# A change to a kernel

A Trainium2 kernel in Tile. Each change is traced through the code before it is run; then its result is given, and at the end why.

## The inputs

From the reference program:

~~~python
D_MODEL = 1024
BATCH = 1
SEQ = 2048
DEPTH = 2
DEC_BATCH = 8
DEC_SEQ = 4
PAST_LEN = 2048
PAGE_SIZE = 128
D_MIX = D_MODEL
HEAD_DIM = 64
ATT_WIDTH = D_MIX // 2
ATT_HEADS = ATT_WIDTH // HEAD_DIM
ATT_KV_HEADS = ATT_HEADS // 4
GROUP = ATT_HEADS // ATT_KV_HEADS
KV_WIDTH = ATT_KV_HEADS * HEAD_DIM
WINDOW = 128
ROPE_DIM = HEAD_DIM // 4
ROPE_THETA = 500000.0
DN_DK = 128
DN_DV = 128
DN_WIDTH = D_MIX - ATT_WIDTH
DN_HEADS = DN_WIDTH // DN_DV
DN_CONV_CH = DN_HEADS * (2 * DN_DK + DN_DV)
CONV_W = 4
CHUNK = 64
N_IN = 2 * ATT_WIDTH + 2 * KV_WIDTH + DN_CONV_CH + DN_WIDTH + 2 * DN_HEADS
EPS = 1e-6
kernel_name = 'hybrid_swa_sink_gated_delta_step'
F32 = jnp.float32
_drawn_inputs = setup_inputs
def setup_inputs(seed: int = 0) -> dict:
    key = jax.random.key(seed)
    ks = jax.random.split(key, 20)
    wb = min(WINDOW, PAST_LEN)
    nrm = jax.random.normal
    x_prompt = nrm(ks[0], (BATCH, SEQ, D_MODEL), F32)
    x_sample = nrm(ks[1], (DEC_BATCH, DEC_SEQ, D_MODEL), F32)
    cache_win_k = nrm(ks[2], (DEPTH, DEC_BATCH, wb, ATT_KV_HEADS, HEAD_DIM), F32)
    cache_win_v = nrm(ks[3], (DEPTH, DEC_BATCH, wb, ATT_KV_HEADS, HEAD_DIM), F32)
    state_conv = nrm(ks[4], (DEPTH, DEC_BATCH, CONV_W - 1, DN_CONV_CH), F32)
    state_delta = 0.1 * nrm(ks[5], (DEPTH, DEC_BATCH, DN_HEADS, DN_DK, DN_DV), F32)
    norm_g = 1.0 + 0.02 * nrm(ks[6], (DEPTH, D_MODEL), F32)
    w_in = nrm(ks[7], (DEPTH, D_MODEL, N_IN), F32) * (D_MODEL ** -0.5)
    q_norm_g = 1.0 + 0.02 * nrm(ks[8], (DEPTH, HEAD_DIM), F32)
    k_norm_g = 1.0 + 0.02 * nrm(ks[9], (DEPTH, HEAD_DIM), F32)
    sinks = 0.5 * nrm(ks[10], (DEPTH, ATT_HEADS), F32)
    conv_w = nrm(ks[11], (DEPTH, CONV_W, DN_CONV_CH), F32) * (CONV_W ** -0.5)
    a_log = jnp.log(jax.random.uniform(ks[12], (DEPTH, DN_HEADS), F32, 1.0, 16.0))
    dt = jnp.exp(jax.random.uniform(ks[13], (DEPTH, DN_HEADS), F32, math.log(1e-3), math.log(1e-1)))
    dt_bias = dt + jnp.log(-jnp.expm1(-dt))
    dn_norm_g = 1.0 + 0.02 * nrm(ks[14], (DEPTH, DN_DV), F32)
    w_out = nrm(ks[15], (DEPTH, D_MIX, D_MODEL), F32) * (D_MIX ** -0.5)
    return {'x_prompt': x_prompt, 'x_sample': x_sample, 'cache_win_k': cache_win_k,
            'cache_win_v': cache_win_v, 'state_conv': state_conv, 'state_delta': state_delta,
            'norm_g': norm_g, 'w_in': w_in, 'q_norm_g': q_norm_g, 'k_norm_g': k_norm_g,
            'sinks': sinks, 'conv_w': conv_w, 'a_log': a_log, 'dt_bias': dt_bias,
            'dn_norm_g': dn_norm_g, 'w_out': w_out}
def setup_inputs(seed=0):
    import zlib
    import numpy as np
    out = dict(_drawn_inputs(seed))
    spreads = {}
    factors = {'q_norm_g': 32.147, 'sinks': 200.0, 'dn_norm_g': 5.034}
    for name, (base, spread) in spreads.items():
        noise = np.random.default_rng([zlib.crc32(name.encode()), seed]).standard_normal(out[name].shape)
        drawn = base * np.exp(spread * noise) if base else spread * noise
        out[name] = __import__('jax').numpy.asarray(drawn.astype(out[name].dtype))
    for name, factor in factors.items():
        out[name] = (out[name] * factor).astype(out[name].dtype)
    return out
~~~

## The kernel

This version passes the check below. Parts that the changes do not touch are left out, as marked.

~~~python
from contextlib import ExitStack, nullcontext
from types import SimpleNamespace
import numpy as np
import concourse.bass as bass
import concourse.tile as tile
from concourse import mybir
from concourse._compat import with_exitstack
F32 = mybir.dt.float32
F32R = mybir.dt.float32r
BF16 = mybir.dt.bfloat16
I32 = mybir.dt.int32
AF = mybir.ActivationFunctionType
ALU = mybir.AluOpType
AX = mybir.AxisListType
P = 128
D = 1024
SEQ = 2048
DEPTH = 2
NB_S = 8
LS = 4
TS = NB_S * LS
PAST = 2048
HD = 64
WIN = 128
DC = 1536
EPS = 1e-6
T = 512
NG = SEQ // T
NT = T // P
W0C = 264
NEG = -1.0e30
LOG1P_C = [1.0 / (2 * n + 1) for n in range(8)]
BLOCKS = [(True, 0), (True, 1), (False, 0), (True, 2), (True, 3), (True, 4), (True, 5), (False, 1), (True, 6), (True, 7)]
Z_KQV = (W0C, W0C + 1024, W0C + 1536)
Z_AQ, Z_DG, Z_AG = W0C + 512, W0C + 2048, W0C + 2560
C_ID, C_U, C_SU, C_SL = 0, 128, 256, 384
C_END = 512
W = dict(k1=8, pre0=13, pre1=19, q0=18, q1=27, ir0=20, ir1=((32,) + (27,) * 3), iv0=(36, 31, 31, 31), iv1=(41, 36, 36, 36), att0=24, att1=47,
         qk0=29, qk1=35, sc0=(41,) * 4, sc1=52, sa0=-4, sa1=12, sp0=8, sp1=24, sh=(57, 66, 75, 84), shl=11, sx0=24, sx1=40, wla=4, wraw=3, xn0=2, xn1=8,
         md0=53, md1=55, ma0=45)
R3 = 3 * TS
S_COS, S_SIN, S_U, S_B, S_TRI, S_STR, S_BM = 0, 16, 32, 128, 224, 256, 288
S_END = 296
def _constants():
# ... lines 45 to 50 left out
    tri = np.where(i[:, None] <= i[None, :], 0.0, NEG)
    half = 8
    inv = np.power(np.float32(500000.0), -np.arange(half, dtype=np.float32) / np.float32(half)).astype(np.float32)
    def tables(pos):
        ang = pos.astype(np.float32)[:, None] * inv[None, :]
        co, si = np.cos(ang), np.sin(ang)
        return np.concatenate([co, co], 1), np.concatenate([-si, si], 1)
# ... lines 58 to 89 left out
def run(gen):
    while True:
        try:
            next(gen)
        except StopIteration as e:
            return e.value
class Tasks:
    def __init__(self):
        self.t = []
        self.at = 0
    def add(self, gen, n, s, e):
        self.t.append([gen, n, s, e, 0])
    def step(self):
        self.at += 1
        for x in self.t:
            gen, n, s, e, done = x
            if self.at > s:
                want = n if self.at >= e else n * (self.at - s) // (e - s)
                while x[4] < want:
                    next(gen, None)
                    x[4] += 1
                if self.at >= e:
                    for _ in gen:
                        pass
        self.t = [x for x in self.t if self.at < x[3]]
@with_exitstack
def hybrid_kernel(ctx, tc, a):
    nc = tc.nc
    V, A, G, PE = nc.vector, nc.scalar, nc.gpsimd, nc.tensor
    def pool(name, bufs=1, space=None):
        kw = {} if space is None else {"space": space}
        return ctx.enter_context(tc.tile_pool(name=name, bufs=bufs, **kw))
    cp = pool("cp")
    lp = pool("lp")
    tp_ = pool("tp")
    gp = pool("gp")
    wp = pool("wp")
    wk = pool("wk")
    f4p = pool("f4p")
    f2p = pool("f2p")
    sm = pool("sm", 2)
    dr = pool("dr", 1, bass.MemoryType.DRAM)
    ps_mm = pool("ps_mm", 4, bass.MemoryType.PSUM)
    ps_x = pool("ps_x", 4, bass.MemoryType.PSUM)
    def f4(shape, dt=F32, name="f4"):
        return f4p.tile(shape, dt, tag="f4", name=name, bufs=5)
    def f2(shape, dt=F32, name="f2"):
        return f2p.tile(shape, dt, tag="f2", name=name, bufs=9)
    def g8(shape, name):
        return gp.tile(shape, F32, tag="g8", name=name, bufs=3)
    def mmt(shape):
        return ps_mm.tile(shape, F32, tag="mm", name="mm")
    def xt_(shape):
        return ps_x.tile(shape, F32, tag="x", name="px")
    def smt(shape, nm, bufs=2):
        return sm.tile(shape, F32, tag=nm, name=nm, bufs=bufs)
    dma = nc.sync.dma_start
    cst = cp.tile([P, C_END], F32, name="cst")
    ident = cst[:, C_ID:C_ID + P]
    umat = cst[:, C_U:C_U + P]
    supper, slower = cst[:, C_SU:C_SU + P], cst[:, C_SL:C_SL + P]
    ones = cp.tile([P, P], F32, name="ones")
    identb = cp.tile([P, P], BF16, name="identb")
    tsb = cp.tile([P, P + 16], BF16, name="tsb")
    trib, selb = tsb[:, 0:P], tsb[:, P:]
    cs_s = cp.tile([R3, S_END], F32, name="cs_s")
    sel = cp.tile([P, 2, P], F32, name="sel")
    junk = cp.tile([P, P], BF16, name="junk")
    negc = cp.tile([P, 1], F32, name="negc")
    def rsqrt(out, x):
        n, m = x.shape
        t = sm.tile([P, 16], F32, tag="rs_t", name="rs_t", bufs=2)[:n, :m]
        V.tensor_scalar(t.bitcast(I32), x.bitcast(I32), 1, None, op0=ALU.logical_shift_right)
        V.tensor_scalar(out.bitcast(I32), t.bitcast(I32), -1, 0x5F3759DF, op0=ALU.mult, op1=ALU.add)
        for _ in range(3):
            V.scalar_tensor_tensor(t, out, -0.5, x, op0=ALU.mult, op1=ALU.mult)
            V.tensor_mul(t, t, out)
            V.scalar_tensor_tensor(out, t, 1.5, out, op0=ALU.add, op1=ALU.mult)
    def silu2(out, z, n, m):
        th = f2([P, m], name="th")
        A.activation(th[:n], z, AF.Tanh, scale=0.5)
        V.scalar_tensor_tensor(out, th[:n], 1.0, z, op0=ALU.add, op1=ALU.mult)
    kT = gp.tile([P, 4, (NT + 1) * P], F32R, tag="kT", name="kT", bufs=1)
    y1 = dr.tile([NG, 8, P, T], F32, name="y1")
    ys1 = dr.tile([TS, D], F32, name="ys1")
    def pieces_of(l):
        for k in range(8):
            yield a["w0"][l, :, k:k + 1, :]
        for feat, b in BLOCKS:
            if feat:
                for i in range(4):
                    yield a["wf"][l, b, :, 2 * i:2 * i + 2, :]
            else:
                for k in range(8):
                    yield a["wt"][l, b, :, k:k + 1, :]
        for b in range(2):
            for k in range(8):
                yield a["w_out"][l, b, :, k:k + 1, :]
    def pieces():
        for l in range(DEPTH):
            stash = []
            for gi in range(NG):
                for n, src in enumerate(pieces_of(l)):
                    if gi == 0:
                        kk, m = src.shape[1:]
                        stash.append(dr.tile([P, 2, kk, m], F32, name=f"hl{l}_{n}"))
                    yield src, stash[n], gi == 0
    wsrc = pieces()
    wready = []
    def fetch(first=False):
        while len(wready) < W["wla"]:
            src, half, split = next(wsrc, (None, None, None))
            if src is None:
                break
            kk, m = src.shape[1:]
            with nullcontext() if first else tc.high_priority():
                if split:
                    raw = wp.tile([P, kk, m], F32, tag="raw", name="raw", bufs=W["wraw"])
                    dma(raw, src)
                hl = wp.tile([P, 2, kk, m], F32R, tag="hl", name="hl", bufs=W["wla"] + 1)
                if split:
                    A.copy(hl[:, 0], raw)
                    G.tensor_sub(hl[:, 1], raw, hl[:, 0].bitcast(F32))
                else:
                    dma(hl.bitcast(F32), half)
            wready.append((hl[:, 0], hl[:, 1], (half, hl.bitcast(F32)) if split else None))
    def getw():
        fetch()
        w = wready.pop(0)
        if w[2]:
            dma(*w[2])
        return w
    PASSES = ((0, 0), (0, 1), (1, 0))
    tk = Tasks()
    def layer(l):
        L = SimpleNamespace(l=l)
        def lt(shape, nm, src=None):
            t = lp.tile(shape, F32, tag=nm, name=nm, bufs=1)
            if src is not None:
                dma(t, src)
            return t
        L.x_in, L.xs_in = (a["x_prompt"], a["x_sample"]) if l == 0 else (y1, ys1)
        L.y_out, L.ys_out = (y1, ys1) if l == 0 else (a["y_prompt"], a["y_sample"])
        L.g8 = smt([P, 8], "g8")
        dma(L.g8, a["norm_g"][l])
        yield L
        L.pb = lt([P, 144], "pb", a["pb"][l].partition_broadcast(P))
        L.pc = lt([P, 51], "pc", a["pc"][l])
        L.qkg = L.pb[:, 0:128].rearrange("p (a d) -> p a d", a=2)
        L.sinks, alog, L.dtb = L.pb[:, 128:136], L.pb[:, 136:140], L.pb[:, 140:144]
        L.convw = L.pc[:, 0:48].rearrange("p (a j) -> p a j", j=4)
        L.sink_s, dng, L.gqv = L.pc[:, 48:49], L.pc[:, 49:50], L.pc[:, 50:51]
        L.nsink = lt([P, 8], "nsink")
        V.tensor_scalar(L.nsink, L.sinks, -1.0, None, op0=ALU.mult)
        L.nsink_s = lt([P, 1], "nsink_s")
        V.tensor_scalar(L.nsink_s, L.sink_s, -1.0, None, op0=ALU.mult)
        L.ealog = lt([P, 4], "ealog")
        A.activation(L.ealog, alog, AF.Exp)
        L.dngh = lt([P, 1], "dngh")
        V.tensor_scalar(L.dngh, dng, 0.5, None, op0=ALU.mult)
        L.halo = lt([P, 12, 3], "halo")
        V.memset(L.halo, 0.0)
        L.S = gp.tile([P, 4, P], F32, tag="S", name="S", bufs=2)
        V.memset(L.S, 0.0)
        L.vt = None
        L.zs = dr.tile([TS, 3336], F32, name=f"zs{l}")
        L.xxs = dr.tile([NB_S, 7, DC], F32, name=f"xxs{l}")
        dma(L.xxs[:, 0:3, :], a["state_conv"][l])
        yield
    def x_norm(L, gi, out, first=False):
        xs = []
        for i in range(4):
            x = f4([P, 2, T], name="x")
            dma(x, L.x_in[gi, 2 * i:2 * i + 2].rearrange("k p t -> p k t"))
            xs += [x[:, 0], x[:, 1]]
        yield
        for k in range(8):
            sq = f2([P, T], name="xsq")
            A.activation(sq, xs[k], AF.Square)
            if k == 0:
                acc = sq
            else:
# ... lines 272 to 281 left out
        R = xt_([P, T])
        for tt in range(NT):
            PE.matmul(R[:, tt * P:(tt + 1) * P], rs[:, tt:tt + 1].to_broadcast([P, P]), ident, start=True, stop=True)
        if not first:
            pr, R = R, f2([P, T], name="R")
            A.copy(R, pr)
        out += [xs, R]
        yield
    def x_scale(L, kh, x, out):
        xT = tp_.tile([P, 2, 4, T], F32R, tag="T", name="xT", bufs=2)
        out.append(xT)
        xs, R = x
        for i in range(4):
            k = 4 * kh + i
            V.scalar_tensor_tensor(xs[k], xs[k], L.g8[:, k:k + 1], R, op0=ALU.mult, op1=ALU.mult)
            A.copy(xT[:, 0, i], xs[k])
            V.tensor_sub(xT[:, 1, i], xs[k], xT[:, 0, i].bitcast(F32))
            yield
    def sx_stage(L, out):
        xst = f4([TS, D], name="xst")
        dma(xst, L.xs_in)
        yield
        ss, rs = smt([TS, 1], "sxss"), smt([TS, 1], "sxrs")
        A.activation(f2([TS, D], BF16, name="xsq"), xst, AF.Square, accum_out=ss)
        V.tensor_scalar(ss, ss, 1.0 / D, EPS, op0=ALU.mult, op1=ALU.add)
        rsqrt(rs, ss)
        yield
        V.tensor_scalar(xst, xst, rs, None, op0=ALU.mult)
        yield
        sT = wk.tile([P, 8, 2, TS], F32R, tag="sT", name="sxT", bufs=1)
        pt = xt_([P, 8, TS])
        for k in range(8):
            PE.transpose(pt[:, k, :], xst[:, k * P:(k + 1) * P], ident[:TS, :TS])
        sx = f2([P, 8, TS], name="sx")
        V.tensor_mul(sx, pt, L.g8.unsqueeze(2).to_broadcast([P, 8, TS]))
        A.copy(sT[:, :, 0], sx)
        V.tensor_sub(sT[:, :, 1], sx, sT[:, :, 0].bitcast(F32))
        out.append(sT)
        yield
    def head_norm_rope(x, n, gain, cos, sin):
        _, aa, bb, _ = x.shape
        m = aa * bb
        xf = x.rearrange("p a b d -> p (a b) d")
# ... lines 325 to 331 left out
        V.tensor_mul(xf, xf, r[:n, :m].unsqueeze(2).to_broadcast([n, m, HD]))
        if gain is not None:
            V.tensor_mul(xf, xf, gain[:n].unsqueeze(1).to_broadcast([n, m, HD]))
        tt = f2([P, 2, 16, 16], name="rope")
# ... lines 336 to 366 left out
    def delta_out(po, rq, rq2, gate, on, n):
        m = po.shape[1]
        so = smt([P, 4], "so")[:n, :m]
        for h in range(m):
            A.activation(junk[:n], po[:n, h], AF.Square, accum_out=so[:, h:h + 1])
        V.tensor_mul(so, so, rq2)
        V.tensor_scalar(so, so, EPS, None, op0=ALU.add)
        ro = smt([P, 4], "ro")[:n, :m]
        rsqrt(ro, so)
        V.tensor_mul(ro, ro, rq)
        for h in range(m):
            V.scalar_tensor_tensor(on[:n, h], po[:n, h], ro[:, h:h + 1], gate[:n, h], op0=ALU.mult, op1=ALU.mult)
    def qscale(ss, n, m):
        rq = smt([P, 16], "rq")[:n, :m]
        rsqrt(rq, ss)
        V.tensor_scalar(rq, rq, P ** -0.5, None, op0=ALU.mult)
        rq2 = smt([P, 16], "rq2")[:n, :m]
        V.scalar_tensor_tensor(rq2, rq, 1.0 / P, rq, op0=ALU.mult, op1=ALU.mult)
        return rq, rq2
    def kscale(ss, b2, n, m):
        cc = smt([P, 16], "cc")[:n, :m]
        V.reciprocal(cc, ss)
        V.scalar_tensor_tensor(cc, cc, 0.5, b2, op0=ALU.mult, op1=ALU.mult)
        sqv = smt([P, 16], "sqv")[:n, :m]
        rsqrt(sqv, ss)
        V.scalar_tensor_tensor(sqv, sqv, 0.5, ss, op0=ALU.mult, op1=ALU.mult)
        return cc, sqv
    def block(X, n, kpp, feat, consume, sg=None, every=1):
# ... lines 395 to 398 left out
        for i in range(np_):
            w = getw()
            held.append((i, w))
            if feat or i > 1:
                todo = [(i, w, u) for u in range(na)]
            elif i == 0:
                todo = [(i, w, u) for u in range(na // 2)]
            else:
                todo = [(i, w, u) for u in range(na // 2)] + [x + (u,) for x in held for u in range(na // 2, na)]
            for j, ww_, u in todo:
                us = slice(u * P, (u + 1) * P)
                for kk in range(kpp):
                    k = kpp * j + kk
                    for q, (xh, wh) in enumerate(PASSES):
                        xx, ww = X(k)[:, xh], ww_[wh][:, kk]
                        lhs, rhs = (ww[:, us], xx) if feat else (xx[:, us], ww)
                        PE.matmul(pss[u], lhs, rhs, start=(k == 0 and q == 0), stop=(k == 7 and q == 2))
                if j == np_ - 1:
                    consume(u, pss[u])
            if sg is not None:
                sg.step(w)
            if i % every == every - 1:
                tk.step()
    class SampleProducts:
        def __init__(self, sT, blocks):
            self.gen = self.run(sT, blocks)
            next(self.gen)
        def step(self, piece):
            try:
                self.gen.send(piece)
            except StopIteration:
                pass
        def run(self, sT, blocks):
            w = yield
            for n, kpp, consume in blocks:
                pz = xt_([2 * TS, n])
                for i in range(8 // kpp):
                    for kk in range(kpp):
                        k = kpp * i + kk
                        if k:
                            PE.matmul(pz[0:TS], sT[:, k, 0], w[1][:, kk], start=False, stop=False)
                        PE.matmul(pz, sT[:, k].rearrange("p a b -> p (a b)"), w[0][:, kk], start=(k == 0), stop=(k == 7))
                        if not k:
                            PE.matmul(pz[0:TS], sT[:, k, 0], w[1][:, kk], start=False, stop=False)
                    if i == 8 // kpp - 1:
                        zt = f2([TS, n], name="zt")
                        A.copy(zt, pz[0:TS])
                        V.tensor_add(zt, zt, pz[TS:2 * TS])
                        consume(zt)
                    w = yield
    def sample_projections(L, sT):
        zcol = [0]
        def zstore(zt):
            n = zt.shape[1]
            dma(L.zs[:, zcol[0]:zcol[0] + n], zt)
            zcol[0] += n
        return SampleProducts(sT, [(W0C, 1, zstore)] + [(256, 2, zstore) if feat else (512, 1, zstore) for feat, _ in BLOCKS])
    def group(L, gi, xT, sg):
        l, halo, convw = L.l, L.halo, L.convw
        t0, at0 = gi * T, tk.at
        g = {}
        def add(gen, n, s, e):
            tk.add(gen, n, at0 + s, at0 + e)
        def proj(n, kpp, feat, consume, every=1):
            block(lambda k: xT[k // 4][:, :, k % 4], n, kpp, feat, consume, sg, every)
# ... lines 464 to 477 left out
        NC = NT * 4
        cosq, sinq = smt([P, NT, 16], "cosq", 1), smt([P, NT, 16], "sinq", 1)
        def gain(s, n):
            return L.qkg[:, 1, s:s + n].unsqueeze(1).to_broadcast([P, NT, n])
# ... lines 482 to 484 left out
        def kv_consume(tt, ps):
            A.copy(kall[:, tt], ps[:, 0:128])
            vt = wk.tile([P, P], F32, tag="vt", name="vt", bufs=5)
            V.tensor_copy(vt, ps[:, 128:256])
            V.tensor_copy(g["ba"][:, tt, :], ps[:, 256:264])
            vts.append(vt)
        def k_task():
            head_norm_rope(kall, P, L.qkg[:, 0], cos, sin)
# ... lines 493 to 507 left out
        def gate_task():
# ... lines 509 to 517 left out
            G3 = g["G3"] = sm.tile([P, P], BF16, tag="G3", name="G3", bufs=2)
# ... lines 519 to 528 left out
            GG = smt([P, 2, NC], "GG")
# ... lines 530 to 542 left out
        def q_task(qhs):
# ... lines 544 to 547 left out
            for tt in range(NT):
                q = gp.tile([P, 4, 2, P], F32R, tag="q", name="q", bufs=5)
# ... lines 550 to 553 left out
                for kv in range(2):
                    r, o = (slice(HD * s, HD * s + HD) for s in (kv, 1 - kv))
                    A.copy(q[r, :, kv], pt[r])
                    V.tensor_sub(q[o, :, kv], pt[r], q[r, :, kv].bitcast(F32))
                g["q"].append(q)
                yield
        def att_task():
            g["m0"] = []
            up = supper.bitcast(I32).unsqueeze(1).to_broadcast([P, 2, P])
            def scores(tt, jp, Pt):
                head = gi == 0 and tt == 0
                c0 = P if head else 0
                sps = [xt_([P, 2, 2 * P]) for _ in range(2)]
# ... lines 567 to 572 left out
                for kv in range(2):
                    s = Pt[:, kv, 2 * jp:2 * jp + 2]
                    A.copy(s, sps[kv][:, :, P:])
                    V.copy_predicated(s, up, negc.unsqueeze(1).to_broadcast([P, 2, P]) if head else sps[kv][:, :, 0:P])
            def softmax(Pt):
# ... lines 578 to 598 left out
            def turn(tt, Pt, kv, PT):
                pt = xt_([P, 4, P])
                for j in range(4):
                    PE.transpose(pt[:, j, :], Pt[:, kv, j], ident)
                for kb in range(1 if gi == 0 and tt == 0 else 0, 2):
                    ptt = PT[kv, kb] = f2([P, 4, P], name="PT")
                    V.tensor_mul(ptt, pt, (umat if kb else slower).unsqueeze(1).to_broadcast([P, 4, P]))
            def values(tt, PT):
                head = gi == 0 and tt == 0
                po = xt_([P, T])
                for kb in range(1 if head else 0, 2):
                    for kv in range(2):
                        PE.matmul(po[kv * HD:kv * HD + HD, :], vts[tt + kb][:, kv * HD:kv * HD + HD],
                                  PT[kv, kb].rearrange("p a b -> p (a b)"), start=(kb == 0 or head), stop=(kb == 1))
                if tt % 2 == 0:
                    g["m0"].append(gp.tile([P, 2, 4, P], F32, tag="q", name="m0", bufs=5))
                A.copy(g["m0"][tt // 2][:, tt % 2], po.rearrange("p (a b) -> p a b", a=4))
            last = None
            for tt in range(NT + 1):
                if tt < NT:
                    Pt = f4([P, 2, 4, P], name="Pt")
                    scores(tt, 0, Pt)
                    yield
                if last is not None:
                    turn(tt - 1, last, 0, PT)
                    yield
                if tt < NT:
                    scores(tt, 1, Pt)
                    softmax(Pt)
                    yield
                if last is not None:
                    turn(tt - 1, last, 1, PT)
                    yield
                    values(tt - 1, PT)
                    yield
                last, PT = Pt, {}
        KQ = gp.tile([P, 4, 2, T], F32, tag="KQ", name="KQ", bufs=1)
        def conv_tile(ft, ps, dest):
            A.activation(dest, ps, AF.Copy, scale=convw[:, ft, 3:4])
            for d in range(1, 4):
                w = convw[:, ft, 3 - d:4 - d]
                V.scalar_tensor_tensor(dest[:, d:], ps[:, 0:T - d], w, dest[:, d:], op0=ALU.mult, op1=ALU.add)
            V.tensor_copy(halo[:, ft, :], ps[:, T - 3:T])
            if gi > 0:
                V.tensor_add(dest[:, 0:3], dest[:, 0:3], hc[:, ft])
            silu2(dest, dest, P, T)
        def pre_task():
            ssk = smt([P, NC], "ssk")
            cc = g["cc"] = smt([P, NC], "cck")
            ck = smt([P, NC], "ck")
            Kd = g["Kd"] = g8([P, NT, 4, P], "Kd")
            AK = g["AK"] = gp.tile([P, NC, 2, P], F32, tag="AK", name="AK", bufs=1)
            ad = g["ad"] = dr.tile([NC, 4, 32, 32], F32, tag="ad", name="ad", bufs=2)
            for c in range(NT):
                cs = slice(c * P, (c + 1) * P)
                c4 = slice(4 * c, 4 * c + 4)
                pk = xt_([P, 4, P])
                for h in range(4):
                    PE.transpose(pk[:, h], KQ[:, h, 0, cs], ident)
                for h in range(4):
                    A.activation(junk, pk[:, h], AF.Square, accum_out=ssk[:, 4 * c + h:4 * c + h + 1])
                V.tensor_scalar(ssk[:, c4], ssk[:, c4], 4 * EPS, None, op0=ALU.add)
                V.reciprocal(cc[:, c4], ssk[:, c4])
                V.scalar_tensor_tensor(cc[:, c4], cc[:, c4], 0.5, g["b2"][:, c4], op0=ALU.mult, op1=ALU.mult)
                V.tensor_mul(ck[:, c4], cc[:, c4], g["ekd"][:, c4])
                V.tensor_mul(Kd[:, c], pk, ck[:, c4].unsqueeze(2).to_broadcast([P, 4, P]))
                pgr = xt_([P, 4, P])
                for h in range(4):
                    PE.matmul(pgr[:, h], selb[:, 4 * c + h:4 * c + h + 1].to_broadcast([P, P]), g["G3"], start=(h == 0),
                              stop=False, skip_group_check=True)
                    PE.matmul(pgr[:, h], identb, trib, start=False, stop=(h == 3), skip_group_check=True)
                for h in range(4):
                    ch = 4 * c + h
                    A.activation(AK[:, ch, 1], pgr[:, h], AF.Exp, bias=g["nG"][:, ch:ch + 1])
                yield
                pa = xt_([P, 4, P])
                for h in range(4):
                    PE.matmul(pa[:, h], KQ[:, h, 0, cs], KQ[:, h, 0, cs], start=True, stop=True)
                for h in range(4):
                    ch = 4 * c + h
                    V.scalar_tensor_tensor(AK[:, ch, 0], pa[:, h], cc[:, ch:ch + 1], AK[:, ch, 1], op0=ALU.mult,
                                           op1=ALU.mult)
                for bq in range(4):
                    b = slice(32 * bq, 32 * bq + 32)
                    dma(ad[4 * c:4 * c + 4, bq].rearrange("h j i -> j h i"), AK[b, 4 * c:4 * c + 4, 0, b])
                yield
            sqv = g["sqv"] = smt([P, NC], "sqvk")
            rsqrt(sqv, ssk)
            V.scalar_tensor_tensor(sqv, sqv, 0.5, ssk, op0=ALU.mult, op1=ALU.mult)
        nblk = NC * 4
        def inv_rows():
            ad = g["ad"]
            if gi > 0:
                At = [wp.tile([P, 16, 32], F32, tag="raw", name="At", bufs=W["wraw"]) for _ in range(2)]
            else:
                At = f4([P, 32, 32], name="At")
                At = [At[:, 0:16], At[:, 16:32]]
            Xh = f2([P, 32, 16], name="Xh")
            V.memset(Xh, 0.0)
            for hf in range(2):
                r = slice(nblk * hf, nblk * hf + nblk)
                for i in range(2):
                    dma(At[i][r], ad.rearrange("a b j i -> (a b) j i")[:, 16 * i:16 * i + 16])
                V.memset(Xh[r].rearrange("p a b -> p (a b)")[:, 16 * hf:512:33], 1.0)
            yield
            for j in range(31):
                n, m = 31 - j, j // 2 + 1
                pr = f2([P, n, m], name="pr")
                G.tensor_mul(pr, At[j // 16][:, j % 16, j + 1:].unsqueeze(2).to_broadcast([P, n, m]),
                             Xh[:, j, 0:m].unsqueeze(1).to_broadcast([P, n, m]))
                G.tensor_sub(Xh[:, j + 1:, 0:m], Xh[:, j + 1:, 0:m], pr)
                yield
            X = g["X"] = f4([nblk, 32, 32], name="X")
            for hf in range(2):
                G.tensor_copy(X[:, :, hf:32:2], Xh[nblk * hf:nblk * hf + nblk])
            yield
        def inv_task():
            AK, X = g["AK"], g["X"]
            xd = dr.tile([NC, 4, 32, 32], F32, tag="xd", name="xd", bufs=2)
            dma(xd.rearrange("a b i j -> (a b) i j"), X)
            Xd = f2([P, NC, 32], name="Xd")
            dma(Xd, xd.rearrange("a b i j -> (b i) a j"))
            Xc = f4([64, NC, 64], name="Xc")
            dma(Xc[0:32, :, 0:32], xd[:, 0].rearrange("a i j -> i a j"))
            dma(Xc[32:64, :, 32:64], xd[:, 1].rearrange("a i j -> i a j"))
            V.memset(Xc[0:32, :, 32:64], 0.0)
            yield
            for bq in range(4):
                b = slice(32 * bq, 32 * bq + 32)
                V.transpose(AK[b, :, 0, b], Xd[b])
            p1 = xt_([P, NC, 32])
            for ch in range(NC):
                for p in range(2):
                    r0, r1 = 64 * p, 64 * p + 32
                    PE.matmul(p1[r1:r1 + 32, ch], AK[r0:r0 + 32, ch, 0, r1:r1 + 32], Xd[r0:r0 + 32, ch], start=True,
                              stop=True, tile_position=(r0, r1))
            T1 = f2([P, NC, 32], name="T1")
            A.copy(T1[32:64], p1[32:64])
            V.tensor_copy(T1[96:128], p1[96:128])
            yield
            p2 = xt_([P, NC, 32])
            for ch in range(NC):
                for p in range(2):
                    r0, r1 = 64 * p, 64 * p + 32
                    y22 = AK[r1:r1 + 32, ch, 0, r1:r1 + 32]
                    PE.matmul(p2[r0:r0 + 32, ch], T1[r1:r1 + 32, ch], y22, start=True, stop=True, tile_position=(r1, r0))
                    if p == 0:
                        PE.matmul(p2[r1:r1 + 32, ch], y22, T1[r1:r1 + 32, ch], start=True, stop=True,
                                  tile_position=(r1, r1))
            for p in range(2):
                r0, r1 = 64 * p, 64 * p + 32
                V.tensor_scalar(AK[r0:r0 + 32, :, 0, r1:r1 + 32], p2[r0:r0 + 32], -1.0, None, op0=ALU.mult)
            A.mul(Xc[32:64, :, 0:32], p2[32:64], -1.0)
            yield
            T2 = f4([P, NC, 64], name="T2")
            def first(p3, ch, i):
                PE.matmul(p3[64:128, i], AK[0:64, ch, 0, 64:128], Xc[:, ch], start=True, stop=True, tile_position=(0, 64))
            def second(p4, ch, i):
                PE.matmul(p4[0:64, i], T2[64:128, ch], AK[64:128, ch, 0, 64:128], start=True, stop=True,
                          tile_position=(64, 0))
            nh = NC // 8
            for hf in range(nh + 1):
                p3 = xt_([P, 8, 64]) if hf < nh else None
                p4 = xt_([P, 8, 64]) if hf else None
                for i in range(8):
                    if hf:
                        second(p4, 8 * hf - 8 + i, i)
                    if hf < nh:
                        first(p3, 8 * hf + i, i)
                if hf < nh:
                    A.copy(T2[64:128, 8 * hf:8 * hf + 8], p3[64:128])
                if hf:
                    V.tensor_scalar(AK[0:64, 8 * hf - 8:8 * hf, 0, 64:128], p4[0:64], -1.0, None, op0=ALU.mult)
                yield
        def qk_task():
            AK = g["AK"]
# ... lines 775 to 792 left out
        def v_consume(h, ps):
            vT = f2([P, T], name="vT")
            conv_tile(8 + h, ps, vT)
            pv = xt_([P, NT, P])
            for c in range(NT):
                PE.transpose(pv[:, c], vT[:, c * P:(c + 1) * P], ident)
            V.tensor_mul(g["vp"][:, :, h, :], pv,
                         g["sqv"].rearrange("p (c h) -> p c h", h=4)[:, :, h].unsqueeze(2).to_broadcast([P, NT, P]))
        def scan_task():
            AK, Kd, vp = g["AK"], g["Kd"], g["vp"]
            g["on"] = []
            for c in range(NT):
                S = L.S
# ... lines 806 to 824 left out
                w = f2([P, 4, P], name="w")
                A.copy(w, pw)
                yield
                psu = xt_([P, 4, P])
                for h in range(4):
                    PE.matmul(psu[:, h], Kd[:, c, h], w[:, h], start=True, stop=True)
                S2 = L.S = gp.tile([P, 4, P], F32, tag="S", name="S", bufs=2)
# ... lines 832 to 839 left out
                delta_out(oq, g["rq"][:, c4], g["rq2"][:, c4], g["dgate"][:, c].rearrange("p (h d) -> p h d", h=4), oq, P)
                g["on"].append(oq)
                yield
            if gi == NG - 1:
                dma(a["p_delta"][l, 0].rearrange("h k v -> k h v"), L.S)
        def mixd_task():
            mixD = g["mixD"] = tp_.tile([P, 2, 4, T], F32R, tag="T", name="mixD", bufs=2)
            for c in range(NT):
                pt = xt_([P, 4, P])
                for h in range(4):
                    PE.transpose(pt[:, h], g["on"][c][:, h], ident)
                dst = mixD[:, :, :, c * P:(c + 1) * P]
                A.activation(dst[:, 0], pt, AF.Copy, scale=L.dngh)
                V.scalar_tensor_tensor(dst[:, 1], pt, L.dngh, dst[:, 0].bitcast(F32), op0=ALU.mult, op1=ALU.subtract)
                yield
        def conv_state():
            ph = xt_([36, P])
            PE.transpose(ph, halo.rearrange("p a b -> p (a b)"), ident)
            hs = f2([36, P], name="hs")
            V.tensor_copy(hs, ph)
            for kind, off in ((0, 512), (1, 0), (2, 1024)):
                for h in range(4):
                    dma(a["p_conv"][l, 0][:, off + h * P:off + (h + 1) * P], hs[12 * kind + 3 * h:12 * kind + 3 * h + 3, :])
            yield
# ... lines 864 to 870 left out
        def q_consume(u, ps):
            for hb in range(2):
                A.copy(qhs[hb][:, u], ps[:, 256 * hb:256 * hb + 256].rearrange("p (a d) -> p a d", d=HD))
        proj(512, 1, False, q_consume)
        add(q_task(qhs), 6, W["q0"], W["q1"])
# ... lines 876 to 891 left out
        def ag_consume(j, ps):
            gt = gts[j] = f2([P, T], name="gt")
            silu2(gt, ps, P, T)
        def mixa_task():
            mixA = g["mixA"] = tp_.tile([P, 2, 4, T], F32R, tag="T", name="mixA", bufs=2)
            for j in range(4):
                for hf in range(2):
                    cs = slice(hf * T // 2, (hf + 1) * T // 2)
                    m, gt = g["m0"][hf][:, :, j], gts[j][:, cs].rearrange("p (a b) -> p a b", a=2)
                    hi, lo = (mixA[:, s, j, cs].rearrange("p (a b) -> p a b", a=2) for s in range(2))
                    V.tensor_mul(m, m, gt)
                    A.copy(hi, m)
                    G.tensor_sub(lo, m, hi.bitcast(F32))
                if j == 1:
                    yield
# ... lines 907 to 912 left out
    def out_proj(L, gi, g, smT):
        sg = None
        if smT is not None:
            yts = [f2([TS, T], name="yt") for _ in range(2)]
            for cb in range(2):
                dma(yts[cb], L.xs_in[:, cb * T:(cb + 1) * T])
            def sconsume(cb):
                def f(zt):
                    V.tensor_add(yts[cb], yts[cb], zt)
                    dma(L.ys_out[:, cb * T:(cb + 1) * T], yts[cb])
                return f
# ... lines 924 to 928 left out
            def consume(u, ps):
                V.tensor_add(xr[u], ps, xr[u])
                dma(L.y_out[gi, 4 * cb + u], xr[u])
            block(lambda k: g["mixD" if k > 3 else "mixA"][:, :, k % 4], T, 1, True, consume, sg)
    us, bs = cs_s[:TS, S_U:S_U + R3], cs_s[:TS, S_B:S_B + R3]
    BM = cs_s[:, S_BM:S_BM + NB_S]
    def s1(shape, nm):
        return smt(shape, nm, 1)
    def sample_att(L):
        l, zs, n = L.l, L.zs, TS
        smT = L.smT = wk.tile([P, 8, 2, TS], F32R, tag="sT", name="smT", bufs=1)
# ... lines 940 to 947 left out
        for i, part in ((0, qk[:, 0:2]), (1, qk[:, 2:10])):
            head_norm_rope(part.unsqueeze(1), n, L.qkg[:, i], cs_s[:n, S_COS:S_COS + 16].unsqueeze(1),
                           cs_s[:n, S_SIN:S_SIN + 16].unsqueeze(1))
            yield
        for src, dst, new in ((a["cache_win_k"], a["s_win_k"], qk[:n, 0:2, :]),
                              (a["cache_win_v"], a["s_win_v"], vn.rearrange("t (a d) -> t a d", d=HD))):
            dma(dst[l, :, 0:WIN - LS], src[l, :, LS:WIN])
            for b in range(NB_S):
                dma(dst[l, b, WIN - LS:WIN], new[b * LS:(b + 1) * LS])
# ... lines 957 to 973 left out
        for hb in range(2):
            pt = xt_([P, 4, P])
            for b in range(4):
                PE.transpose(pt[:, b], kc[:, 4 * hb + b], ident)
            A.copy(kcT[:, 4 * hb:4 * hb + 4], pt)
        yield
        pS = xt_([P, 2, 256])
# ... lines 981 to 1007 left out
        PsT = f2([P, 2, P], name="PsT")
        A.copy(PsT, pt)
        PnT = f2([n, 2, P], name="PnT")
        V.tensor_copy(PnT, pt2)
# ... lines 1012 to 1038 left out
        V.tensor_mul(att, att, gt)
        A.copy(smT[:, 0:4, 0], att)
        V.tensor_sub(smT[:, 0:4, 1], att, smT[:, 0:4, 0].bitcast(F32))
        yield
    def sample_pre(L):
# ... lines 1044 to 1051 left out
        for kind, off in kinds:
# ... lines 1053 to 1066 left out
            ys = wk.tile([P, 4, n], F32, tag="skqv", name="skqv", bufs=3)
            silu2(ys.rearrange("p a b -> p (a b)"), y.rearrange("p a b -> p (a b)"), P, 4 * n)
            L.kqv.append(ys)
            yield
        ba = s1([P, 1, 8], "bas")
# ... lines 1072 to 1079 left out
        GG = s1([R3, 2, 4], "sGG")
# ... lines 1081 to 1123 left out
    def sample_head(L, h):
# ... lines 1125 to 1147 left out
        G.memset(kq, 0.0)
        for i, y in enumerate((kT, qT)):
            V.tensor_copy(kq[:, :, LS * i:LS * i + LS], y.rearrange("p (b l) -> p b l", l=LS))
        A.copy(kv3[:, 0], kT.unsqueeze(1).to_broadcast([P, 3, n]))
        A.copy(kv3[:, 1], vT.unsqueeze(1).to_broadcast([P, 3, n]))
        yield
        pkq = xt_([P, 2, P])
        for b in range(NB_S):
            r0 = 32 * (b % 4)
            PE.matmul(pkq[r0:r0 + 32, b // 4], kq[:, b], S0[:, b], start=True, stop=True, tile_position=(0, r0))
        A.copy(kqs, pkq)
        yield
        pt = xt_([P, 3, P])
# ... lines 1161 to 1164 left out
        V.tensor_scalar(r, pt[:R3, 2], L.ssqv[:, hs], None, op0=ALU.mult)
        V.scalar_tensor_tensor(r, pt[:R3, 0], L.neG[:, hs], r, op0=ALU.mult, op1=ALU.add)
        V.tensor_copy(o[:, 0], pt[R3:, 0])
        V.tensor_scalar(o[:, 0], o[:, 0], L.eG[:n, hs], None, op0=ALU.mult)
        V.tensor_scalar(kd, pt[:R3, 1], L.sck[:, hs], None, op0=ALU.mult)
        kd3 = wk.tile([R3, P], F32R, tag="kd3", name="kd3", bufs=1)
        V.tensor_copy(kd3, kd)
        V.tensor_sub(kd3[n:2 * n], kd[n:2 * n], kd3[n:2 * n].bitcast(F32))
        yield
        w = r
        for i in range(LS - 1):
            pm = xt_([R3, P])
            PE.matmul(pm, AKs[:, 0].rearrange("p a b -> p (a b)"), w[:n], start=True, stop=True)
            w2 = hw[:, 1 + i % 2]
            V.tensor_sub(w2, r, pm)
            w = w2
            yield
        pm = xt_([n, P])
        PE.matmul(pm, AKs[:, 1, 0], w[:n], start=True, stop=True)
        V.tensor_add(o[:, 0], o[:, 0], pm)
        w3 = wk.tile([R3, P], F32R, tag="w3", name="w3", bufs=1)
        V.tensor_copy(w3, w)
        V.tensor_sub(w3[2 * n:3 * n], w[2 * n:3 * n], w3[2 * n:3 * n].bitcast(F32))
        wbd = f4([R3, NB_S, P], F32R, name="wbd")
        V.tensor_mul(wbd, w3.bitcast(F32).unsqueeze(1).to_broadcast([R3, NB_S, P]),
                     BM.unsqueeze(2).to_broadcast([R3, NB_S, P]))
        yield
        for hb in range(2):
            pu = xt_([P, 4, P])
            PE.matmul(pu, kd3, wbd[:, 4 * hb:4 * hb + 4], start=True, stop=True)
            for b in range(4):
                bb = 4 * hb + b
                V.scalar_tensor_tensor(S0[:, bb], S0[:, bb], L.glb[:, h, bb:bb + 1], pu[:, b], op0=ALU.mult, op1=ALU.add)
        dma(a["s_delta"][l, :, h].rearrange("b k v -> k b v"), S0)
        gate = f2([n, 1, P], name="sgate")
        silu2(gate[:, 0], dg, n, P)
        delta_out(o, L.srq[:n, hs], L.srq2[:n, hs], gate, o, n)
        yield
        pt = xt_([P, n])
        PE.transpose(pt, o[:, 0], ident[:n, :n])
        hi, lo = L.smT[:, 4 + h, 0], L.smT[:, 4 + h, 1]
        A.activation(hi, pt, AF.Copy, scale=L.dngh)
        V.scalar_tensor_tensor(lo, pt, L.dngh, hi.bitcast(F32), op0=ALU.mult, op1=ALU.subtract)
        yield
    xT, x = [], []
    lgen = layer(0)
    L = next(lgen)
    dma(cst[:, 0:P], a["const"][:, 0:P])
    xg = x_norm(L, 0, x, True)
    next(xg)
    fetch(True)
    V.memset(ones, 1.0)
    V.memset(negc, NEG)
    for kv in range(2):
        V.memset(kT[HD * (1 - kv):HD * (2 - kv), 2 + kv].bitcast(F32), 0.0)
    run(xg)
    for kh in range(2):
        run(x_scale(L, kh, x, xT))
    dma(cst[:, P:], a["const"][:, P:])
    dma(cs_s, a["const_s"])
    dma(sel, a["const_k"])
    V.tensor_copy(identb, ident)
    tsf = f2([P, P + 16], name="tsf")
    dma(tsf, a["const_t"])
    V.tensor_copy(tsb, tsf)
    run(lgen)
    for l in range(DEPTH):
        for gi in range(NG):
            at = tk.at
            if gi == 2:
                tk.add(sample_att(L), 10, at + W["sa0"], at + W["sa1"])
                tk.add(sample_pre(L), 11, at + W["sp0"], at + W["sp1"])
                for h in range(4):
                    s = at + W["sh"][h]
                    tk.add(sample_head(L, h), 10, s, s + W["shl"])
            if gi == 0:
                sx = []
                tk.add(sx_stage(L, sx), 4, at + W["sx0"], at + W["sx1"])
            sg = sample_projections(L, sx[0]) if gi == 1 else None
            g = group(L, gi, xT, sg)
            at, xT, x, Ln, gn = tk.at, [], [], L, gi + 1
            if gi == NG - 1 and l < DEPTH - 1:
                lgen = layer(l + 1)
                Ln, gn = next(lgen), 0
                tk.add(lgen, 1, at + 4, at + 8)
            if gn < NG:
                tk.add(x_norm(Ln, gn, x), 7, at + W["xn0"], at + W["xn1"])
                for kh in range(2):
                    tk.add(x_scale(Ln, kh, x, xT), 4, at + 11 + 4 * kh, at + 15 + 2 * kh)
            out_proj(L, gi, g, L.smT if gi == NG - 1 else None)
            L = Ln
_OUTS = [
    ("y_prompt", (NG, 8, P, T)), ("y_sample", (NB_S, LS, D)),
    ("p_win_k", (DEPTH, 1, WIN, 2, HD)), ("p_win_v", (DEPTH, 1, WIN, 2, HD)),
    ("p_conv", (DEPTH, 1, 3, DC)), ("p_delta", (DEPTH, 1, 4, P, P)),
    ("s_win_k", (DEPTH, NB_S, WIN, 2, HD)), ("s_win_v", (DEPTH, NB_S, WIN, 2, HD)),
    ("s_conv", (DEPTH, NB_S, 3, DC)), ("s_delta", (DEPTH, NB_S, 4, P, P)),
]
def _layout(inputs):
    x = {k: np.asarray(v) for k, v in inputs.items()}
    heads = [kv * 4 + j for j in range(4) for kv in range(2)]
    perm = np.concatenate([np.arange(h * HD, (h + 1) * HD) for h in heads])
    r = np.arange
    first = np.concatenate([r(512, 640), r(640, 768), r(3328, 3336)])
    feat = np.concatenate([r(1792, 2304), r(1280, 1792), r(2304, 2816), 768 + perm])
    tok = np.concatenate([perm, r(2816, 3328)])
    rows = lambda v: v.reshape(DEPTH, P, -1)
    gqv = np.concatenate([np.ones((DEPTH, 16), np.float32), x["q_norm_g"][:, 16:]] * 2, 1)
    convw = x["conv_w"].reshape(DEPTH, 4, 3, 4, P)[:, :, [1, 0, 2]].transpose(0, 4, 2, 3, 1)
    sinks = np.stack([np.repeat(x["sinks"], LS, axis=1)] * 4, 1)
    w = x["w_in"]
    out = {
        "x_prompt": x["x_prompt"].reshape(NG, T, 8, P).transpose(0, 2, 3, 1),
        "x_sample": x["x_sample"].reshape(TS, D),
        "w0": w[:, :, first].reshape(DEPTH, 8, P, W0C).transpose(0, 2, 1, 3),
        "wf": w[:, :, feat].reshape(DEPTH, 8, P, 8, 256).transpose(0, 3, 2, 1, 4),
        "wt": w[:, :, tok].reshape(DEPTH, 8, P, 2, 512).transpose(0, 3, 2, 1, 4),
        "w_out": x["w_out"][:, np.concatenate([perm, r(512, 1024)]), :].reshape(DEPTH, 8, P, 2, 512).transpose(0, 3, 2, 1, 4),
        "norm_g": x["norm_g"].reshape(DEPTH, 8, P).transpose(0, 2, 1),
        "pb": np.concatenate([x["k_norm_g"], x["q_norm_g"], x["sinks"], x["a_log"], x["dt_bias"]], 1),
        "pc": np.concatenate([rows(convw), rows(sinks), rows(x["dn_norm_g"]), rows(gqv)], 2),
        "cache_win_k": x["cache_win_k"], "cache_win_v": x["cache_win_v"],
        "state_conv": x["state_conv"], "state_delta": x["state_delta"],
    }
    out["const"], out["const_s"], out["const_m"], out["const_t"], out["const_r"], out["const_k"] = _constants()
    return {k: np.ascontiguousarray(v) for k, v in out.items()}
def kernel(**inputs):
    import concourse.bacc as _bacc
    from concourse.bass_utils import run_bass_kernel_spmd as _run
    nc = _bacc.Bacc("TRN2", target_bir_lowering=False, num_devices=1)
    arrays, aps = {}, {}
    for name, v in _layout(inputs).items():
        arrays[f"in_{name}_dram"] = v
        aps[name] = nc.dram_tensor(f"in_{name}_dram", v.shape, mybir.dt.from_np(v.dtype), kind="ExternalInput").ap()
    for i, (name, shape) in enumerate(_OUTS):
        ap = nc.dram_tensor(f"out_{i}_dram", shape, F32, kind="ExternalOutput").ap()
        if name == "y_sample":
            ap = ap.rearrange("b t d -> (b t) d")
        aps[name] = ap
    with tile.TileContext(nc) as tc:
        hybrid_kernel(tc, aps)
    r = _run(nc, [arrays], core_ids=[0])
    out = [np.asarray(r.results[0][f"out_{i}_dram"]) for i in range(len(_OUTS))]
    out[0] = np.ascontiguousarray(out[0].reshape(NG, D, T).transpose(0, 2, 1)).reshape(1, SEQ, D)
    return tuple(out)
~~~

## The check

Each version is built for the chip and then run in the instruction-level simulator with its race detector on. The run must end, and the outputs must be finite and agree with the reference within bounds. A version can fail by a data race, a semaphore race, a deadlock, NaN or inf, wrong values, a read of memory that it has not written, or a refusal by the build. The simulator fills memory that was never written with NaN and refuses most reads of bytes that still belong to an earlier tile. Tile gives a tile its slot at its first write; tiles of one tag take their slots in the order in which the code first writes them, while other ready work may be reordered; a deadlock over slots is found when the kernel is built.

## Change 1, to the kernel above

~~~diff
--- before.py
+++ after.py
@@ -187,13 +187,26 @@
                 yield a["w_out"][l, b, :, k:k + 1, :]
     def pieces():
         for l in range(DEPTH):
-            stash = []
             for gi in range(NG):
-                for n, src in enumerate(pieces_of(l)):
-                    if gi == 0:
-                        kk, m = src.shape[1:]
-                        stash.append(dr.tile([P, 2, kk, m], F32, name=f"hl{l}_{n}"))
-                    yield src, stash[n], gi == 0
+                for src, half in zip(pieces_of(l), halves[l]):
+                    yield src, half, gi == 0 and l == 0
+    halves = [[dr.tile([P, 2, *src.shape[1:]], F32, name=f"hl{l}_{n}") for n, src in enumerate(pieces_of(l))]
+              for l in range(DEPTH)]
+    def presplit(l, n0, n1):
+        raw, todo = None, list(zip(pieces_of(l), halves[l]))[n0:n1] + [(None, None)]
+        for src, half in todo:
+            if raw is not None:
+                halve(raw, to)
+            if src is not None:
+                raw, to = wp.tile([P, *src.shape[1:]], F32R, tag="raw", name="raw", bufs=W["wraw"]), half
+                dma(raw.bitcast(F32), src)
+            yield
+    def halve(raw, to):
+        hi = wp.tile(list(raw.shape), F32R, tag="raw", name="hi", bufs=W["wraw"])
+        A.copy(hi, raw.bitcast(F32))
+        G.tensor_sub(raw, raw.bitcast(F32), hi.bitcast(F32))
+        dma(to[:, 0], hi.bitcast(F32))
+        dma(to[:, 1], raw.bitcast(F32))
     wsrc = pieces()
     wready = []
     def fetch(first=False):
@@ -688,7 +701,7 @@
         nblk = NC * 4
         def inv_rows():
             ad = g["ad"]
-            if gi > 0:
+            if gi > 0 or l > 0:
                 At = [wp.tile([P, 16, 32], F32, tag="raw", name="At", bufs=W["wraw"]) for _ in range(2)]
             else:
                 At = f4([P, 32, 32], name="At")
@@ -1237,6 +1250,10 @@
                 for h in range(4):
                     s = at + W["sh"][h]
                     tk.add(sample_head(L, h), 10, s, s + W["shl"])
+            if gi > 0 and l < DEPTH - 1:
+                n = 23 * (gi - 1)
+                tk.add(presplit(l + 1, n, n + 7), 8, at + 1, at + 17)
+                tk.add(presplit(l + 1, n + 7, n + 23), 17, at + 33, at + 67)
             if gi == 0:
                 sx = []
                 tk.add(sx_stage(L, sx), 4, at + W["sx0"], at + W["sx1"])
~~~

### Trace

**Step 1. The diff, hunk by hunk.**
- Hunk 1a, `pieces`: the per-layer `stash` goes. Each piece is paired with `halves[l]`, and the split flag becomes `gi == 0 and l == 0`. It touches DRAM tiles `hl{l}_{n}` of pool `dr`.
- Hunk 1b, `halves`: it makes all `hl` DRAM tiles for both layers up front, shape `[P, 2, kk, m]`.
- Hunk 1c, `presplit` and `halve`: new generators that load weight pieces into tag `raw` of pool `wp` (3 slots), split them on ScalarE and GpSimd, and store them to `halves`.
- Hunk 2, `inv_rows`: the `raw`-tag form of `At` is now also used when `l > 0` at `gi == 0`; the `f4` form stays for layer 0, group 0.
- Hunk 3, main loop: for `gi > 0 and l < DEPTH - 1`, two `presplit` tasks over index ranges built from `n = 23 * (gi - 1)`.

**Step 2. Who writes `halves[0]`?** With `l == 0` and `gi == 0` the flag is True, so `fetch` loads `raw`, fills `hl[:, 0]` and `hl[:, 1]`, and `getw` runs `dma(*w[2])`, which stores `hl` to `half`. Every piece of layer 0 passes through `getw` in group 0. Groups 1 to 3 read with `dma(hl.bitcast(F32), half)`. The tiles carry the same pairing by position, since both sides enumerate `pieces_of(l)` in one order. Layer 0 is whole.

**Step 3. Who writes `halves[1]`?** For `l == 1` the flag is False in all four groups, so `fetch` never loads `src`, and `w[2]` is None, so `getw` stores nothing. The only writer is `halve`, through `dma(to[:, 0], ...)` and `dma(to[:, 1], ...)`. Coverage then depends on the ranges handed to `presplit`.

Count of pieces in `pieces_of`: the first loop yields 8. `BLOCKS` has ten entries: eight True (0 to 7) and two False (0 and 1). The True ones give 8 × 4 = 32, the False ones 2 × 8 = 16. `w_out` gives 2 × 8 = 16. The sum is 8 + 32 + 16 + 16 = 72, indices 0 to 71.

Ranges at `l == 0`:
- `gi = 1`: n = 0, ranges [0, 7) and [7, 23).
- `gi = 2`: n = 23, ranges [23, 30) and [30, 46).
- `gi = 3`: n = 46, ranges [46, 53) and [53, 69).

The union is [0, 69). Indices 69, 70 and 71 are missing. Is there another caller? `presplit` appears only in hunk 3, and at `l == 1` the guard `l < DEPTH - 1` is 1 < 1, False. So `hl1_69`, `hl1_70` and `hl1_71` are never written.

**Step 4. Does the slice lose or add an element elsewhere?** The list is `list(zip(...))[n0:n1] + [(None, None)]`. Operator order puts the sentinel after the slice, so for [53, 69) there are 16 pieces plus one sentinel, matching 17 steps; for 7 pieces, 8 steps. On the sentinel the last `raw` is halved. Each piece in the slice is therefore stored, and none outside it. The slice does not reach past 69.

**Step 5. Are the three tiles read?** The last 16 indices, 56 to 71, are `w_out`: b = 0 takes 56 to 63, b = 1 takes 64 to 71. So 69 to 71 are b = 1, k = 5, 6, 7 of layer 1. `block(..., T, 1, True, consume, sg)` in `out_proj` takes pieces through `getw`, and `fetch` issues `dma(hl.bitcast(F32), half)` for each in layer 1, group 0 onward. That is a DMA read of DRAM bytes no instruction has written. The check fills such bytes with NaN; if the DMA read were let through, they would then enter `PE.matmul(pss[u], lhs, rhs, ...)` and the `y_prompt` sums of columns 512 to 1023. The fault is met on any schedule.

**Step 6. Is a covered piece read before it is stored?** Prefetch depth is 4, so the first layer 1 pieces are fetched late in layer 0, group 3, while pieces 0 to 22 are stored in group 1. Pieces 53 to 68 are stored by step at + 67 of group 3, ahead of their layer 1 turn in trace order. Tile tracks the tile's write and read, so the DMA read waits. No loss here.

**Step 7. Slots of tag `raw`.** Within `presplit` a trip first runs `halve`, allocating `hi` beside the held `raw`, then makes the next `raw`. Three slots hold old raw, `hi` and new raw. `inv_rows` for `gi > 0` starts at `W["ir0"]` = 20 and ends at 27, between the two tasks (at + 17 and at + 33), where `At` takes two slots. The first task drains fully at its end, since `step` runs `for _ in gen`. The code order therefore has the earlier holders' last uses before `At` needs them, if the omitted `add` lines use these windows; those lines are left out. At `l == 1`, group 0, no fetch uses `raw`, so hunk 2 meets free slots.

**Step 8. Operands and space.** `raw` is `[P, 1, 512]`, `[P, 2, 256]` or `[P, 1, 264]`, at most 2048 bytes per partition, the size the slot already has. `hi` matches it. `A.copy` and `G.tensor_sub` read and write SBUF only; the Trainium skill's PSUM page bars GpSimd from PSUM, and none is touched. `G.tensor_sub(raw, raw..., hi...)` writes in place, element on element. The DMAs keep F32 on both sides through `bitcast`, so no cast is asked of the SP queue, which the Trainium skill's DMA page would confine to GpSimd. The `hl` DRAM tiles number 144, as before.

**Step 9. Weighing.** Hunks 1a, 2 and the slot use close on the printed lines. The fault is the count: 3 × 23 = 69 against 72. It is certain, and does not depend on timing. The first event is the read of never-written `hl1_69`, whether the builder or the simulator reports it; NaN in `y_prompt` would be its later form if the DMA read were let through. The forecast is a failure by a read of unwritten memory.

Verdict before the run: it reads memory that it has not written, or goes out of bounds (chance of passing: 3 in 100).

### Result

The version produced NaN or inf.

~~~text
NonfiniteError: hl1_69_242 has 131072 nan elements, 100%
~~~

## Trying a fix

Step 3 found it: ranges of 23 leave pieces 69 to 71 without a writer. The message's hl1_69 is the first of them, and 131072 is 128 × 2 × 1 × 512, the whole tile. Three groups need 24 pieces each; the longer second window takes the extra one.

~~~diff
--- before.py
+++ after.py
@@ -1252,7 +1252,7 @@
                     tk.add(sample_head(L, h), 10, s, s + W["shl"])
             if gi > 0 and l < DEPTH - 1:
-                n = 23 * (gi - 1)
+                n = 24 * (gi - 1)
                 tk.add(presplit(l + 1, n, n + 7), 8, at + 1, at + 17)
-                tk.add(presplit(l + 1, n + 7, n + 23), 17, at + 33, at + 67)
+                tk.add(presplit(l + 1, n + 7, n + 24), 18, at + 33, at + 67)
             if gi == 0:
                 sx = []
~~~

The ranges become [0, 24), [24, 48) and [48, 72), so every layer 1 tile gets both halves. The second task takes 18 steps for 17 pieces and its sentinel, inside the same window, and the slot pattern of tag raw stays. The message came only at piece 69, after most of layer 1 group 0 in code order, which favours the rest; a later race or a value fault could still show. Chance of passing: 93 in 100.

The patched version passed the check.

The pass confirms the count: the patch cures the fault, adds no order and gives up no part of the change. The patched version was not run on a chip. Ending the last group's second range at the list's end, with its steps raised to match, would also give the three pieces a writer (not run).

## Why change 1 failed

Every byte of a stored weight piece that is read here must have been written before the read. The rule and the NaN fill come from the stated check. Before the change, group 0 of each layer split and stored every piece it used. A chip would be harmed too (not run): three layer 1 `w_out` pieces would hold whatever DRAM held.

The trace in hindsight. Step 3 decided it, and the cause was right. Step 9 and the verdict miss the class: they forecast a "failure by a read of unwritten memory", and the result is NaN or inf. The message names the weight tile and no output, so "NaN in `y_prompt` would be its later form" was not tested. Step 9 also says too much with "the slot use close on the printed lines", since the windows in step 7 are set in left-out lines.

The other recounted numbers hold: 16 pieces with 17 steps, 7 with 8, `w_out` at 56 to 71, and 144 `hl` DRAM tiles. Step 7 rested on left-out `add` lines, and said so. Step 6's timing also depends on the step count per group, which left-out lines settle in part. The patched version keeps the slot scheme and changes only the ranges and the second task's step count, so the check met no fault in that scheme there. No second fault showed.

To carry over. When the writing of stored pieces moves from their first use to scheduled ranges, count the pieces the generator yields and check that the ranges together cover every index that is read, each stored before its first read.
